# A change to a kernel

A Trainium2 kernel in raw Bass. Each change is traced through the code before it is run; then its result is given, and at the end why.

## The inputs

From the reference program:

~~~python
D_MODEL = 1024
BATCH = 1
SEQ = 512
DEPTH = 1
MIX_WIDTH = D_MODEL
MOBA_HEADS = 4
MOBA_WIDTH = MIX_WIDTH // 4
MOBA_DH = MOBA_WIDTH // MOBA_HEADS
MOBA_BLOCK = 256
MOBA_TOPK = 3
MOBA_Q_CHUNK = 16
MLSTM_HEADS = 4
MLSTM_WIDTH = MIX_WIDTH // 2
MLSTM_DV = MLSTM_WIDTH // MLSTM_HEADS
MLSTM_DQK = MLSTM_DV // 2
MLSTM_CHUNK = 64
MLSTM_CONV = 4
NSA_HEADS = 4
NSA_WIDTH = MIX_WIDTH - MOBA_WIDTH - MLSTM_WIDTH
NSA_DH = NSA_WIDTH // NSA_HEADS
NSA_CMP_LEN = 32
NSA_CMP_STRIDE = 16
NSA_CMP_HIDDEN = 256
NSA_SEL_BLOCK = 64
NSA_TOPN = 8
NSA_WINDOW = 512
NSA_Q_CHUNK = 64
D_FF = 4 * D_MODEL
NORM_EPS = 1e-6
NEG_INF = -1e30
IN_SPLITS = (
    MOBA_WIDTH, MOBA_WIDTH, MOBA_WIDTH,
    MLSTM_HEADS * MLSTM_DQK, MLSTM_HEADS * MLSTM_DQK,
    MLSTM_WIDTH, MLSTM_WIDTH,
    MLSTM_HEADS, MLSTM_HEADS,
    NSA_WIDTH,
    NSA_DH, NSA_DH, NSA_DH, NSA_DH, NSA_DH, NSA_DH,
    3 * NSA_HEADS,
)
D_IN = sum(IN_SPLITS)
kernel_name = 'hybrid_moba_mlstm_nsa_trunk'
def setup_inputs(seed: int = 0) -> dict:
    key = jax.random.key(seed)
    ks = jax.random.split(key, 14)
    f32 = jnp.float32
    def normal(k, shape, scale):
        return jax.random.normal(k, shape, f32) * scale
    qk_width = 2 * MLSTM_HEADS * MLSTM_DQK
    i_bias = normal(ks[5], (DEPTH, MLSTM_HEADS), 0.1)
    f_bias = jnp.linspace(3.0, 6.0, MLSTM_HEADS, dtype=f32)[None, :] + normal(ks[6], (DEPTH, MLSTM_HEADS), 0.1)
    return {
        'x': normal(ks[0], (BATCH, SEQ, D_MODEL), 1.0),
        'norm_g': 1.0 + normal(ks[1], (DEPTH, 4, D_MODEL), 0.02),
        'w_in': normal(ks[2], (DEPTH, D_MODEL, D_IN), D_MODEL ** -0.5),
        'mlstm_conv_w': normal(ks[3], (DEPTH, MLSTM_CONV, qk_width), MLSTM_CONV ** -0.5),
        'mlstm_conv_b': normal(ks[4], (DEPTH, qk_width), 0.02),
        'mlstm_gate_b': jnp.stack([i_bias, f_bias], axis=1),
        'nsa_cmp_pe': normal(ks[7], (DEPTH, 2, NSA_CMP_LEN, NSA_DH), 0.02),
        'nsa_cmp_w1': normal(ks[8], (DEPTH, 2, NSA_CMP_LEN * NSA_DH, NSA_CMP_HIDDEN), (NSA_CMP_LEN * NSA_DH) ** -0.5),
        'nsa_cmp_w2': normal(ks[9], (DEPTH, 2, NSA_CMP_HIDDEN, NSA_DH), NSA_CMP_HIDDEN ** -0.5),
        'head_g': 1.0 + normal(ks[10], (DEPTH, MIX_WIDTH), 0.02),
        'w_out': normal(ks[11], (DEPTH, MIX_WIDTH, D_MODEL), MIX_WIDTH ** -0.5),
        'w_mlp1': normal(ks[12], (DEPTH, D_MODEL, D_FF), D_MODEL ** -0.5),
        'w_mlp2': normal(ks[13], (DEPTH, D_FF, D_MODEL), D_FF ** -0.5),
    }
def setup_inputs(seed=0):
    import zlib
    import numpy as np
    out = dict(_drawn_inputs(seed))
    spreads = {}
    factors = {'mlstm_conv_b': 7.032, 'nsa_cmp_pe': 5.116, 'head_g': 3.844}
    for name, (base, spread) in spreads.items():
        noise = np.random.default_rng([zlib.crc32(name.encode()), seed]).standard_normal(out[name].shape)
        drawn = base * np.exp(spread * noise) if base else spread * noise
        out[name] = jnp.asarray(drawn.astype(out[name].dtype))
    for name, factor in factors.items():
        out[name] = (out[name] * factor).astype(out[name].dtype)
    return out
~~~

## The kernel

This version passes the check below. Parts that the changes do not touch are left out, as marked.

~~~python
from contextlib import ExitStack
import concourse.bass as bass
from concourse import mybir
ALU = mybir.AluOpType
ACT = mybir.ActivationFunctionType
AX = mybir.AxisListType
F32 = mybir.dt.float32
F32R = mybir.dt.float32r
BF16 = mybir.dt.bfloat16
I32 = mybir.dt.int32
P = 128
SEQ = 512
D = 1024
NT = SEQ // P
NC = D // P
DH = 64
DV = 128
HEADS = 4
FF = 4 * D
# ... lines 20 to 22 left out
NCMP = (SEQ - CMP_LEN) // CMP_STRIDE + 1
NP_ = NCMP + 1
MQ, MK, MV, LQ, LK, LV, LO, LI, LF, NQ, KC, VC, KSL, VSL, KWN, VWN, NG, DIN = (
    0, 256, 512, 768, 1024, 1280, 1792, 2304, 2308, 2312, 2568, 2632, 2696, 2760, 2824, 2888, 2952, 2964)
# ... lines 27 to 44 stand in the diff
NU = NT * len(PAIRS)
ML_UNITS = [(p, i) for p in range(2) for i in range(NT)]
ML_BANK = [2, 0]
S_BANK = [2, 3, 0, 1, 7]
# ... lines 49 to 61 left out
PRODUCTS = [(0, 2, True), (3, 4, True), (4, 2, False), (6, 4, False), (5, 2, False), (2, 4, True), (1, 2, False)]
# ... lines 63 to 77 left out
SLOT = {s: n for n, s in enumerate(SLOTS)}
SLOT0 = C_MLP - (C_WO - C_CMP)
def by_sums(n):
    return SLOTS[n][0] == "down" and SLOTS[n][1] < LAST and SLOTS[n][2] in SUM_SLOTS
POOL_SLOTS = [n for n in range(1, len(SLOTS)) if not by_sums(n)]
SUMS = [n for n in range(len(SLOTS)) if by_sums(n)]
def ring_slot(c):
# ... lines 85 to 91 stand in the diff
def split_no(c):
    return c if c < C_CMP else c - (C_WO - C_CMP)
def build(nc, x, norm_g, w_in, conv_w, conv_b, gate_b, cmp_pe, cmp_w1, cmp_w2, head_g, w_out, w1, w2, out):
    ctx = ExitStack()
    with ctx:
        base = (nc.sbuf_base + 63) // 64 * 64
        cursor = [base]
        def at(name, shape, dt, offset):
            return nc.alloc_sbuf_tensor_at(name, shape, dt, offset=offset)
        def put(name, shape, dt):
            size = 2 if dt == BF16 else 4
            for d in shape[1:]:
                size *= d
            size = (size + 63) // 64 * 64
            cursor[0] += size
            return at(name, shape, dt, cursor[0] - size)
        raw = [put(f"raw{r}", [P, CHUNK], F32) for r in range(RAW)]
        ring_h = [put(f"ring_h{r}", [P, CHUNK], F32R) for r in range(3)]
        ring_l = [put(f"ring_l{r}", [P, CHUNK], F32R) for r in range(3)]
        o_xt = cursor[0]
        xT_h = put("xT_h", [P, NC, SEQ], F32R)
        xT_l = put("xT_l", [P, NC, SEQ], F32R)
# ... lines 114 to 117 left out
        xres = put("xres", [P, NT, D], F32)
        gain_a = put("gain_a", [P, D], F32)
        ident = put("ident", [P, P], F32)
        zero1 = put("zero1", [P, 1], F32)
        eps1 = put("eps1", [P, 1], F32)
        stat = put("stat", [P, 256], F32)
# ... lines 124 to 150 left out
        lv1 = at("lv1", [P, NT, HEADS, DV + 1], F32, o_a)
# ... lines 152 to 155 left out
        o_m = o_a + 32896
        mqT = at("mqT", [P, 2, SEQ], F32, o_m)
        mkT = at("mkT", [P, 2, SEQ], F32, o_m + 4096)
        nqT = at("nqT", [P, 2, SEQ], F32, o_m + 8192)
        gain_b = at("gain_b", [P, D], F32, o_m + 8192)
        mq_lo, mk_lo = at("mq_lo", [P, 2, SEQ], F32R, o_m), at("mk_lo", [P, 2, SEQ], F32R, o_m + 4096)
        nk_lo = at("nk_lo", [P, 2, SEQ], F32R, o_m + 12288)
        kselT = at("kselT", [P, SEQ], F32, o_m + 12288)
        kwinT = at("kwinT", [P, SEQ], F32, o_m + 14336)
        zB = at("zB", [P, NT, BN], F32, o_m + 16384)
        hid = at("hid", [P, NT, HEADS, DV + 1], F32, o_m + 22848)
        mq_st = at("mq_st", [P, HEADS, SEQ], F32R, o_m + 22848)
        o_p = o_m + 31104
        probs = at("probs", [P, 3, SEQ], F32, o_p)
# ... lines 170 to 175 stand in the diff
        ysq = at("ysq", [P, SEQ], F32, o_p + 10240)
        junk = at("junk", [P, D], F32, o_p + 8192)
        o_r = o_p + 12288
        g_row = at("g_row", [HEADS, 3, SEQ], F32, o_r)
        m_split = at("m_split", [HEADS, 2, SEQ], F32R, o_r)
        nq_lo = at("nq_lo", [P, 2, SEQ], F32R, o_r)
        mk_st = [at("mk_st0", [P, 2, SEQ], F32R, o_m + 8192), at("mk_st1", [P, 2, SEQ], F32R, o_r)]
        mk_odd = [at("mk_odd0", [P, SEQ], F32R, o_cg), at("mk_odd1", [P, SEQ], F32R, o_r + 4096)]
        junk_w = at("junk_w", [P, D], F32, o_m)
# ... lines 185 to 200 left out
        ps = ctx.enter_context(nc.psum_tensor("ps", [P, 8, 512], F32))
        SS_X, SS_ML, SS_NSA, SS_MB, SS_O, SS_X1, SS_Y = 0, 4, 20, 36, 52, 56, 60
        R_X, R_ML, R_NSA, R_MB, R_O, R_X1, R_Y = 68, 72, 88, 104, 120, 124, 128
        NMAX, RSUM, WK, ROOT = 132, 180, 228, 244
        BASE = 4
        def half_rows(m):
            return slice(DH * m, DH * m + DH)
# ... lines 208 to 211 left out
        def block_of(grid_, odd, i, j):
            if odd:
                return grid_[:, i, j, :]
            up = slice(i.start + 1, i.stop + 1) if isinstance(i, slice) else i + 1
            return grid_[:, j, up, :]
        def sem(name):
# ... lines 218 to 224 stand in the diff
        mq_hi, mq_lo_ready, mk_hi, mk_lo_ready = (sem(n) for n in ("mq_hi", "mq_lo_ready", "mk_hi", "mk_lo_ready"))
        nq_in, mk_in, mq_in = sem("nq_in"), [sem("mk_in0"), sem("mk_in1")], [sem("mq_in0"), sem("mq_in1")]
        ml_in = [sem("ml_in0"), sem("ml_in1")]
        dup_in = sem("dup_in")
        stored = sem("stored")
        consts = sem("consts")
        hi_done, lo_done = sem("hi_done"), sem("lo_done")
        part_used, cmp_used = sem("part_used"), sem("cmp_used")
        x_sq, hn_ready, xt_done, xh_ready, xl_ready = (sem(n) for n in
                                                      ("x_sq", "hn_ready", "xt_done", "xh_ready", "xl_ready"))
        lo_first = sem("lo_first")
# ... lines 236 to 238 left out
        job_done = sem("job_done")
        read_v, read_a = sem("read_v"), sem("read_a")
# ... lines 241 to 265 left out
        sum_ready, sum_lo = sem("sum_ready"), sem("sum_lo")
        down_done, acc_ready, y_sq, res_ready = sem("down_done"), sem("acc_ready"), sem("y_sq"), sem("res_ready")
        base_ready = sem("base_ready")
        yg_ready = sem("yg_ready")
# ... lines 270 to 276 stand in the diff
                return job_done, {C_B + 1: J_B + 4, C_LQ: J_CONV + 2, C_LK: J_CONV + 4, C_LO + 1: J_LO + 4,
                                  C_KVS: J_KS + 1, C_NQ: J_NQ + 2, C_LV + 1: J_LV + 4, C_MQ: J_MQ + 2,
                                  C_MK: J_MK + 2}[c]
            return wo_done, {C_WO + 2: 7, C_WO + 3: 8}[c]
        def slot_free(n):
            if n < 8:
                return released(C_WO + n // 2)
# ... lines 284 to 337 left out
        def size(c):
            n = chunk_parts(c)[0]
            return n * (4 if n > 256 else 8)
        def grid(t, c):
            n = chunk_parts(c)[0]
            return t[:, 0:size(c)].rearrange("p (k n) -> p k n", n=n)
        block = ctx.enter_context(nc.Block())
        @block.sync
        def _(sp):
            def load_chunk(c):
                if c == C_CMP + 2:
                    sp.wait_ge(silu_done, 4)
                elif c == C_CMP + 3:
                    pass
                elif C_WO <= c < C_WO + RAW:
                    sp.wait_ge(cmp_used, c - C_WO + 1)
                elif c >= RAW:
# ... lines 355 to 360 stand in the diff
                for j, ((n0, n), src) in enumerate(parts):
                    if C_CMP <= c < C_WO:
                        dst = view[DH * j:DH * j + DH, :, :]
                    elif C_WO <= c:
                        kk = src.shape[1]
                        dst = view[:, k0:k0 + kk, :]
                        k0 += kk
                    else:
                        dst = view[:, :, n0:n0 + n]
                    sp.dma_start(dst, src).then_inc(raw_in[raw_slot(c)], 16)
# ... lines 371 to 377 stand in the diff
            load_x(2)
            load_x(3)
            sp.dma_start(rows[0:16, :], conv_w[0].rearrange("k (c p) -> (k c) p", p=P)).then_inc(small_in, 16)
            sp.dma_start(rows[16:20, :], conv_b[0].rearrange("(c p) -> c p", p=P)).then_inc(small_in, 16)
            sp.dma_start(rows[20:28, :], head_g[0].rearrange("(c p) -> c p", p=P)).then_inc(small_in, 16)
            sp.dma_start(pe_rows[:].rearrange("l (j d) -> l j d", j=2), cmp_pe[0].rearrange("j l d -> l j d")).then_inc(small_in, 16)
            with nc.allow_non_contiguous_dma(reason="eight gate biases"):
                sp.dma_start(gb[:], gate_b[0].rearrange("j h -> h j")).then_inc(small_in, 16)
            load_chunk(2)
            for s in range(2):
                sp.dma_start(w2k[:, :, s, :], cmp_w2[0, 0].rearrange("(t p) d -> p t d", p=P)).then_inc(small_in, 16)
            sp.dma_start(w2v[:], cmp_w2[0, 1].rearrange("(t p) d -> p t d", p=P)).then_inc(small_in, 16)
            for c in CHUNK_ORDER[3:]:
                if c == C_WO:
                    sp.wait_ge(hn_ready, NT)
                    sp.dma_start(gain_a[:], norm_g[0, 1:2, :].to_broadcast([P, D])).then_inc(gain1_in, 16)
                if c == C_WO + 2:
                    for h in range(HEADS):
                        p, m = divmod(h, 2)
                        sp.wait_ge(nq_lo_ready, h + 1)
                        sp.dma_start(nq_st[half_rows(1 - m), h, :].bitcast(F32), nq_lo[half_rows(m), p, :].bitcast(F32)).then_inc(nq_in, 16)
                load_chunk(c)
            def load_up(q):
                if q < 2:
                    sp.wait_ge(lo_done, split_no(C_MLP - 2 + q) + 1)
                else:
                    for j in range(2):
                        sp.wait_ge(*slot_low(SLOT["up", 2 * (q - 2) + j]))
                sp.dma_start(raw[q % 2][:].rearrange("p (k n) -> p k n", k=8),
                             w1[0, :, 2 * P * q:2 * P * (q + 1)].rearrange("(k p) n -> p k n", p=P)).then_inc(raw_in[q % 2], 16)
            def load_down(b):
                if b == 0:
                    sp.wait_ge(hmt_done, 2 * NT)
                else:
                    sp.wait_ge(*slot_low(SLOT["down", b - 1, 5]))
                    sp.wait_ge(*slot_low(SLOT["down", b - 1, 4]))
                    sp.wait_ge(sum_ready, 4 * b)
                src = w2[0, 512 * b:512 * b + 512, :].rearrange("(q f p) n -> p q f n", q=2, f=2)
                for j in range(2):
                    dst, part = (raw_d[:, j], src[:, j]) if b == LAST else (raw_d[:, :, j], src[:, :, j])
                    sp.dma_start(dst.rearrange("p a n c -> p a (n c)"), part).then_inc(d_in[j], 16)
            for kind, h in MB_ORDER:
                p, m = divmod(h, 2)
                if kind == "k":
                    sp.wait_ge(mk_hi, h + 1)
                    sp.dma_start(mk_st[p][half_rows(1 - m), m, :].bitcast(F32),
                                 mk_st[p][half_rows(m), m, :].bitcast(F32)).then_inc(mk_in[p], 16)
                    if m == 1:
                        sp.wait_ge(mk_lo_ready, 2 * p + 2)
# ... lines 427 to 429 left out
                else:
                    sp.wait_ge(mq_lo_ready, h + 1)
# ... lines 432 to 434 left out
            sp.wait_ge(s_done, 2 * NU)
            sp.dma_start(gain_b[:], norm_g[0, 2:3, :].to_broadcast([P, D])).then_inc(gain2_in, 16)
# ... lines 437 to 445 left out
            sp.wait_ge(*slot_low(SLOT["down", LAST - 1, 2]))
            sp.dma_start(gain_a[:], norm_g[0, 3:4, :].to_broadcast([P, D])).then_inc(gain3_in, 16)
            for t in range(NT):
                for k, half in enumerate((1, 0)):
                    sp.wait_ge(res_ready, 2 * t + k + 1)
                    h0 = 512 * half
                    sp.dma_start(out[0, t * P:(t + 1) * P, h0:h0 + 512], xres[:, t, h0:h0 + 512]).then_inc(stored, 16)
            sp.wait_ge(stored, 16 * 2 * NT)
        def raw_full(c):
            return 16 * sum(len(chunk_parts(k)[1]) for k in range(c + 1) if raw_slot(k) == raw_slot(c))
        @block.gpsimd
        def _(pool):
            nc.gpsimd.memset(ident[:], 0.0).then_inc(consts, 1)
# ... lines 459 to 480 left out
            def low_half(c):
                pool.wait_ge(hi_done, split_no(c) + 1)
# ... lines 483 to 491 left out
            def nq_low(h):
                r = half_rows(h % 2)
                pool.wait_ge(nq_hi, h + 1)
                nc.gpsimd.tensor_tensor(nq_lo[r, h // 2, :], nqT[r, h // 2, :], nq_st[r, h, :].bitcast(F32),
                                        ALU.subtract).then_inc(nq_lo_ready, 1)
                pool.wait_ge(nq_lo_ready, h + 1)
            for h in range(HEADS):
                if h == 2:
                    pool.wait_ge(job_done, J_MB + HEADS)
# ... lines 501 to 530 left out
            pool.wait_ge(lo_done, split_no(C_WO) + 2)
# ... lines 532 to 551 left out
            nc.gpsimd.tensor_tensor(yn, yn, rn, ALU.mult).then_inc(nsa_y, 1)
            for n in POOL_SLOTS:
                pool.wait_ge(hi_done, SLOT0 + n + 1)
# ... lines 555 to 558 left out
                nc.gpsimd.tensor_tensor(slot(ring_l, n), slot_source(n), slot(ring_h, n).bitcast(F32),
                                        ALU.subtract).then_inc(lo_done, 1)
            pool.wait_ge(gain3_in, 16)
            for t in range(NT):
                pool.wait_ge(acc_ready, PER_STRASSEN * LAST + 2 * t + 1)
                nc.gpsimd.tensor_tensor(yg[:, t, :], y[:, t, 0:512], gain_a[:, 0:512], ALU.mult).then_inc(yg_ready, 1)
        @block.scalar
        def _(act):
            def high_half(c):
                act.wait_ge(raw_in[c % RAW], raw_full(c))
                if c == C_WO + 3:
                    act.wait_ge(ml_o, len(ML_UNITS))
                elif c >= 3:
                    act.wait_ge(*released(ring_previous(c)))
                n, r = size(c), ring_slot(c)
                nc.scalar.activation(ring_h[r][:, 0:n], raw[c % RAW][:, 0:n], ACT.Copy).then_inc(hi_done, 1)
            act.wait_ge(eps_set, 1)
            nc.scalar.activation(stat[:, ROOT + 8:ROOT + 9], eps1[:], ACT.Sqrt)
            def root(ss, r, beside=eps1[:]):
                nc.scalar.activation(stat[:, r:r + 1], stat[:, ss:ss + 1], ACT.Sqrt, scale=1.0 / D,
                                     bias=beside).then_inc(root_done, 1)
            def x_root(t):
                act.wait_ge(x_in[t], 16)
                nc.scalar.activation(junk[:], xres[:, t, :], ACT.Square,
                                     accum_out=stat[:, SS_X + t:SS_X + t + 1]).then_inc(x_sq, 1)
# ... lines 584 to 606 stand in the diff
                    act.wait_ge(params_ready, 1)
                nc.scalar.activation(qkT[:, n, :], ps[:, (J_CONV + n) % 8, :], ACT.Identity,
                                     scale=cols[:, 12 + n:13 + n], bias=cols[:, 16 + n:17 + n]).then_inc(conv_lin, 1)
            def conv_sigmoid(n):
                act.wait_ge(conv_acc, n + 1)
                nc.scalar.activation(sig[:, n % 2, :], qkT[:, n, :], ACT.Sigmoid).then_inc(conv_sig, 1)
            for n in range(4):
                conv_linear(n)
# ... lines 615 to 630 stand in the diff
            nc.scalar.activation(g_row[:, 0, :], g_row[:, 0, :], ACT.Exp, scale=-1.0).then_inc(lf_step, 1)
            act.wait_ge(lf_step, 2)
            nc.scalar.activation(g_row[:, 0, :], g_row[:, 0, :], ACT.Ln, bias=1.0).then_inc(lf_ready, 1)
            act.wait_ge(job_done, J_KV + 1)
            act.wait_ge(params_ready, 2)
            nc.scalar.activation(blk[:, :, NCMP], peT[:], ACT.Copy).then_inc(blk_ready, 1)
            for a in range(2):
                src = ps[:, J_KV % 8, :].rearrange("p (n b) -> p b n", b=16)[:, :, a:a + NCMP]
                last = nc.scalar.activation(blk[:, 16 * a:16 * a + 16, 0:NCMP], src, ACT.Copy)
                last.then_inc(read_a if a else blk_ready, 1)
            act.wait_ge(job_done, J_KS + 1)
            nc.scalar.activation(kselT[0:DH, :], ps[0:DH, J_KS % 8, :], ACT.Copy).then_inc(ks_ready, 1)
            nc.scalar.activation(kwinT[DH:P, :], ps[DH:P, J_KS % 8, :], ACT.Copy).then_inc(read_a, 1)
            act.wait_ge(ks_ready, 1)
# ... lines 645 to 652 stand in the diff
            act.wait_ge(job_done, J_GC + 1)
# ... lines 654 to 660 stand in the diff
                nc.scalar.activation(mqT[:, p, :], ps[:, (J_MQ + p) % 8, :], ACT.Copy, scale=DH ** -0.5).then_inc(read_a, 1)
            act.wait_ge(job_done, J_MK + 2)
            act.wait_ge(dup_in, 32)
            for k, keys_ in enumerate((kselT, kwinT)):
                nc.scalar.activation(nk_st[:, k, :], keys_[:], ACT.Copy).then_inc(nk_hi, 1)
            def nq_high(h):
                r = half_rows(h % 2)
                nc.scalar.activation(nq_st[r, h, :], nqT[r, h // 2, :], ACT.Copy).then_inc(nq_hi, 1)
            act.wait_ge(gcol_ready, 1)
            for h in range(HEADS):
                if h == 2:
                    act.wait_ge(read_a, reads(J_NQ + 1)[1])
                    nq_high(0)
                    nq_high(1)
                act.wait_ge(job_done, J_MB + h + 1)
# ... lines 676 to 680 left out
                act.wait_ge(read_a, reads(J_MB + h)[1])
                nc.scalar.activation(zero1[:], zero1[:], ACT.Copy).then_inc(w_exp, 1)
            nq_high(2)
            nq_high(3)
            def ml_evict(u):
                p, i = ML_UNITS[u]
                act.wait_ge(ml_o, u + 1)
                nc.scalar.activation(hid[:, i, 2 * p:2 * p + 2, :],
                                     ps[:, 7 - u % 2, :].rearrange("p (m d) -> p m d", m=2)[:, :, 0:DV + 1],
                                     ACT.Copy).then_inc(ml_used, 1)
            def ml_squares(u):
                p, i = ML_UNITS[u]
                act.wait_ge(ml_used, u + 1)
                for m in range(2):
# ... lines 695 to 698 left out
                    nc.scalar.activation(junkb[:, 0:DV], hid[:, i, h, 0:DV], ACT.Square,
                                         accum_out=stat[:, c:c + 1]).then_inc(ml_ss, 1)
            def moba_high(n):
# ... lines 702 to 704 left out
                if kind == "k":
                    if h == 0:
                        act.wait_ge(cs_done, 1)
                        act.wait_ge(read_v, reads(J_MK + 1)[1])
                    if h == 2:
                        act.wait_ge(co_done, 2)
                    nc.scalar.activation(mk_st[p][r, m, :], mkT[r, p, :], ACT.Copy).then_inc(mk_hi, 1)
                else:
                    if h == 0:
                        act.wait_ge(ml_y, 2)
                        act.wait_ge(read_a, reads(J_MQ + 1)[1])
                    nc.scalar.activation(mq_st[r, h, :], mqT[r, p, :], ACT.Copy).then_inc(mq_hi, 1)
            for u in range(len(ML_UNITS)):
# ... lines 718 to 722 left out
                if u == 3:
                    act.wait_ge(kv_cmp, 1)
                    nc.scalar.activation(kcT[:], ps[:, 4, 0:NP_], ACT.Copy).then_inc(kc_ready, 1)
# ... lines 726 to 734 left out
            def exp(s):
# ... lines 736 to 739 left out
                nc.scalar.activation(probs[:, s % 3, 0:w], ps[:, S_BANK[s % 5], 0:w], ACT.Exp,
                                     bias=stat[:, NMAX + s:NMAX + s + 1],
                                     accum_out=stat[:, RSUM + s:RSUM + s + 1]).then_inc(p_ready, 1)
            def copy_t(u):
# ... lines 744 to 747 left out
                nc.scalar.activation(block_of(pT[:, g % 2], 1, i, slice(0, i + 1)),
                                     ps[:, 5, 0:(i + 1) * P].rearrange("p (j q) -> p j q", q=P), ACT.Copy).then_inc(pt_a, 1)
            def copy_o(g):
# ... lines 751 to 753 left out
                nc.scalar.activation(oT[:], ps[:, O_BANK[g], :], ACT.Copy).then_inc(ot_ready, 1)
# ... lines 755 to 850 left out
            def a_high(q):
# ... lines 852 to 854 left out
                nc.scalar.activation(a_h[:, q % 2, 0:3], squares_of(q)[:, 1:4, :], ACT.Copy).then_inc(ah_ready, 1)
            def a_sum_high(q):
                nc.scalar.activation(a_h[:, q % 2, 3:7], a_sum[q % 2][:], ACT.Copy).then_inc(sh_ready, 1)
# ... lines 858 to 915 left out
            for f in range(FB):
                nc.scalar.activation(last_h[:, f, :], ps[:, up_bank(FB * LAST + f), :], ACT.Copy).then_inc(ah_ready, 1)
            for j in range(4):
                down_high(LAST, j)
            for t in range(NT):
                for e in range(2):
# ... lines 922 to 925 left out
                    nc.scalar.activation(raw[0][:, 0:512], y[:, t, 512 * e:512 * e + 512], ACT.Square,
                                         accum_out=stat[:, cc:cc + 1]).then_inc(y_sq, 1)
# ... lines 928 to 931 left out
        def _(dve):
# ... lines 933 to 942 left out
            def rsqrt_step(r):
                v, a, yv = wide[:, 0:16], wide[:, 16:32], stat[:, r:r + 16]
                link(nc.vector.tensor_tensor(a, yv, yv, ALU.mult))
                link(nc.vector.tensor_tensor(a, a, v, ALU.mult))
                return nc.vector.scalar_tensor_tensor(yv, a, 1.5, yv, ALU.add, ALU.mult)
# ... lines 948 to 952 left out
            def rsqrt1(ss, r, root, n, offset=-0.5 * EPS):
                v, a, yv = stat[:, WK:WK + 1], stat[:, WK + 8:WK + 9], stat[:, r:r + 1]
                dve.wait_ge(root_done, n)
                link(nc.vector.tensor_scalar(v, stat[:, ss:ss + 1], -0.5 / D, offset, ALU.mult, ALU.add))
                link(nc.vector.reciprocal(yv, stat[:, root:root + 1]))
# ... lines 958 to 993 stand in the diff
            dve.wait_ge(params_t, 1)
            nc.vector.tensor_copy(cols[:], ps[:, PARAM_BANK, 0:28]).then_inc(params_ready, 1)
            nc.vector.tensor_copy(peT[:], ps[:, PARAM_BANK, 64:96]).then_inc(params_ready, 1)
            def silu(n):
                dve.wait_ge(conv_sig, n + 1)
                nc.vector.scalar_tensor_tensor(qkT[:, n, :], qkT[:, n, :], 1.0 if n < 2 else DH ** -0.5,
                                               sig[:, n % 2, :], ALU.mult, ALU.mult).then_inc(silu_done, 1)
            for n in range(4):
                dve.wait_ge(conv_lin, n + 1)
                for back in (1, 2, 3):
# ... lines 1004 to 1008 left out
                    else:
                        ins.then_inc(read_v, 1)
                dve.wait_ge(read_v, reads(J_CONV + n)[1])
                nc.vector.tensor_copy(stat[:, WK:WK + 1], stat[:, WK:WK + 1]).then_inc(conv_acc, 1)
# ... lines 1013 to 1020 left out
            dve.wait_ge(job_done, J_LI + 1)
            nc.vector.scalar_tensor_tensor(g_row[:, 1, :], ps[0:HEADS, J_LI % 8, :], gb[:, 0:1], g_row[:, 0, :],
                                           ALU.add, ALU.subtract).then_inc(read_v, 1)
            dve.wait_ge(read_v, reads(J_LI)[1])
            link(nc.vector.tensor_tensor_scan(g_row[:, 2, :], g_row[:, 1, :], g_row[:, 1, :], 0.0, ALU.max, ALU.max))
            nc.vector.tensor_tensor(g_row[:, 0, :], g_row[:, 0, :], g_row[:, 2, :], ALU.add).then_inc(read_v, 1)
            dve.wait_ge(consts, 2)
            nc.vector.tensor_reduce(fold[:], ident[:].rearrange("p (g n) -> p n g", n=NP_), AX.X, ALU.add
                                    ).then_inc(fold_ready, 1)
            dve.wait_ge(job_done, J_GC + 1)
# ... lines 1031 to 1040 stand in the diff
            for k, keys_ in enumerate((kselT, kwinT)):
                dve.wait_ge(nk_hi, k + 1)
                nc.vector.tensor_tensor(nk_lo[:, k, :], keys_[:], nk_st[:, k, :].bitcast(F32), ALU.subtract).then_inc(nk_lo_ready, 1)
            dve.wait_ge(job_done, J_H + 1)
            for j in range(2):
                last = nc.vector.tensor_copy(hsb[:, j, :], ps[:, CMP_BANK[j], 0:CMP_HID])
            last.then_inc(read_v, 1)
            dve.wait_ge(job_done, J_H + 2)
            nc.vector.tensor_copy(cg[:, 0], ps[:, HT_BANK, 0:4 * NP_].rearrange("p (t n) -> p t n", t=2)).then_inc(read_v, 1)
            def gelu():
                dve.wait_ge(read_v, READER.count("v"))
# ... lines 1052 to 1056 left out
                nc.vector.tensor_tensor(cg[:, 2], cg[:, 2], cg[:, 1], ALU.mult).then_inc(gelu_arg, 1)
# ... lines 1058 to 1091 left out
            def cmp_probs():
# ... lines 1093 to 1098 left out
                nc.vector.tensor_tensor(cv, cv, wide[:, 32:48].rearrange("p (a o) -> p a o", o=1).to_broadcast([P, 16, NP_]),
                                        ALU.mult).then_inc(cs_ready, 1)
# ... lines 1101 to 1115 left out
            for u, (p, i) in enumerate(ML_UNITS):
                w = (i + 1) * P
                for m in range(2):
# ... lines 1119 to 1123 left out
                    nc.vector.tensor_tensor(probsT[:, s % 3, 0:w].rearrange("p (j t) -> p j t", t=P),
                                            ps[:, ML_BANK[u % 2] + m, 0:w].rearrange("p (j t) -> p j t", t=P),
                                            block_of(W[:, h // 2], h % 2, i, slice(0, i + 1)), ALU.mult).then_inc(ml_p, 1)
# ... lines 1127 to 1310 left out
            def a_low(q):
# ... lines 1312 to 1315 left out
                nc.vector.tensor_tensor(a_l[:, q % 2, 3:7], a_sum[q % 2][:], a_h[:, q % 2, 3:7].bitcast(F32),
                                        ALU.subtract).then_inc(al_ready, 1)
# ... lines 1318 to 1334 left out
            def b_sum_low(b, k):
                n = SLOT["down", b, SUM_SLOTS[k]]
                dve.wait_ge(hi_done, SLOT0 + n + 1)
                nc.vector.tensor_tensor(slot(ring_l, n), slot_source(n), slot(ring_h, n).bitcast(F32),
                                        ALU.subtract).then_inc(sum_lo, 1)
# ... lines 1340 to 1358 left out
            for b in range(LAST):
# ... lines 1360 to 1377 left out
                for k in range(7):
# ... lines 1379 to 1391 left out
                    if b == LAST - 1 and 1 <= k <= 4:
                        f = k - 1
                        dve.wait_ge(ah_ready, 2 * LAST + f + 1)
                        nc.vector.tensor_tensor(last_l[:, f, :], ps[:, up_bank(FB * LAST + f), :], last_h[:, f, :].bitcast(F32),
                                                ALU.subtract).then_inc(al_ready, 1)
# ... lines 1397 to 1405 left out
        def _(pe):
            def mm3(o, sh, sl, mh, ml, start, stop):
                nc.tensor.matmul(o, sh, mh, start=start, stop=False)
                nc.tensor.matmul(o, sh, ml, start=False, stop=False)
                return nc.tensor.matmul(o, sl, mh, start=False, stop=stop)
            def bank_free(n):
                if n >= 8:
                    pe.wait_ge(*reads(n - 8))
            def chunk(c):
                pe.wait_ge(lo_done, split_no(c) + 1)
                if c in SHARED:
                    pe.wait_ge(lo_first, SHARED.index(c) + 1)
                r = ring_slot(c)
                return grid(ring_h[r], c), grid(ring_l[r], c)
# ... lines 1420 to 1437 stand in the diff
                        elif t == NT - 1:
                            last.then_inc(part_used, 1)
                        if q == 0 and t < NT - 1:
                            x_transposes(t + 1)
            def token_group(j0, c0, n):
                for q in range(2):
                    wh, wl = chunk(c0 + q)
                    for t in range(NT):
                        if q == 0:
                            bank_free(j0 + t)
                        for k in range(4):
                            kk = 4 * q + k
                            last = mm3(ps[:, (j0 + t) % 8, 0:n], xT_h[:, kk, t * P:(t + 1) * P], xT_l[:, kk, t * P:(t + 1) * P],
                                       wh[:, k, :], wl[:, k, :], kk == 0, kk == NC - 1)
                        if q == 1:
                            last.then_inc(job_done, 1)
                        elif t == NT - 1:
                            last.then_inc(part_used, 1)
            def feature_group(j0, c):
# ... lines 1457 to 1477 stand in the diff
                    last = nc.tensor.transpose(ps[0:HEADS, job % 8, t * P:(t + 1) * P], zB[:, t, b0:b0 + HEADS], ident[:])
                last.then_inc(job_done, 1)
            feature_group(J_KV, C_KVS)
            feature_group(J_NQ, C_NQ)
            bank_free(J_GC)
            pe.wait_ge(read_v, reads(J_LF)[1])
            for k, r in enumerate((1, 0)):
                for t in range(NT):
# ... lines 1486 to 1492 stand in the diff
                bank_free(J_MB + h)
                if h == 0:
                    pe.wait_ge(m_ready, 2)
                nc.tensor.matmul(ps[:, (J_MB + h) % 8, :], sel[:, h, :], m_split[:, 0, :], start=True, stop=False)
                nc.tensor.matmul(ps[:, (J_MB + h) % 8, :], sel[:, h, :], m_split[:, 1, :], start=False, stop=True).then_inc(job_done, 1)
            pe.wait_ge(*reads(J_MQ))
            pe.wait_ge(*reads(J_MQ + 1))
            pe.wait_ge(blk_ready, 2)
            pe.wait_ge(*reads(J_KV))
            for q in range(4):
                c = C_CMP + q
                pe.wait_ge(raw_in[raw_slot(c)], raw_full(c))
# ... lines 1505 to 1512 left out
                last.then_inc(job_done if q == 3 else cmp_used, 1)
# ... lines 1514 to 1523 left out
            def ml_values(u):
                p, i = ML_UNITS[u]
                pe.wait_ge(ml_p, 2 * u + 2)
                if u == 1:
                    pe.wait_ge(*reads(J_MB + HEADS - 1))
# ... lines 1529 to 1560 left out
            pe.wait_ge(*reads(J_MK + 1))
            pe.wait_ge(*reads(J_MB))
            ml_scores(0)
            pe.wait_ge(*reads(J_MB + 1))
            pe.wait_ge(read_v, reads(J_H)[1])
# ... lines 1566 to 1571 left out
            last.then_inc(job_done, 1)
# ... lines 1573 to 1677 left out
            def project(t, half, k_lo, k_hi):
                for k in range(k_lo, k_hi):
                    kset, kk = divmod(k, 4)
                    wh, wl = grid(ring_h[ring_slot(C_WO + 2 * kset + half)], C_WO), grid(ring_l[ring_slot(C_WO + 2 * kset + half)], C_WO)
# ... lines 1682 to 1734 left out
            def up_part(f, t0, t1):
                wh, wl = mlp_slot(SLOT["up", f])
# ... lines 1737 to 1744 left out
            def product(b, k, s, wh, wl):
                a, _, fresh = PRODUCTS[k]
# ... lines 1747 to 1757 left out
            def down(b):
                pe.wait_ge(al_ready, 2 * b + 2)
                for k in range(7):
                    wh, wl = mlp_slot(SLOT["down", b, k])
                    for s in range(2):
                        product(b, k, s, wh, wl)
            def down_last():
                slots = [mlp_slot(SLOT["down", LAST, j]) for j in range(4)]
                pe.wait_ge(al_ready, 2 * LAST + FB)
                for t in range(NT):
                    if t >= 2:
                        pe.wait_ge(acc_ready, PER_STRASSEN * (LAST - 1) + (12 if t == 2 else 14))
                    for e in range(2):
                        for f in range(FB):
                            wh, wl = slots[2 * e + f // 2]
# ... lines 1773 to 1808 left out
~~~

## The check

Each version is built for the chip and then run in the instruction-level simulator with its race detector on. The run must end, and the outputs must be finite and agree with the reference within bounds. A version can fail by a data race, a semaphore race, a deadlock, NaN or inf, wrong values, a read of memory that it has not written, or a refusal by the build. The simulator fills memory that was never written with NaN and refuses most reads of bytes that still belong to an earlier tile. The race detector takes semaphore waits and drains, with what follows from them, as order. Queue order serves between TensorE's matmuls and transposes, except in the row-tile case below; on another engine it does not order a compute instruction's write after an earlier compute instruction's read, whatever the distance. It also counts as data races, when nothing orders them, two engines on one PSUM bank and 32-partition quadrant, reads included; two matmuls from different row tiles of one tiling mode into one bank and quadrant; and two Pool instructions in which different Q7 cores both read or both write the same 16 partitions, the cores being counted from each operand's start partition. A wait on an engine's compute instruction covers its earlier compute instructions. Most reads of SBUF or PSUM bytes last written under another tensor's name are refused, padding included.

## Change 1, to the kernel above

~~~diff
--- before.py
+++ after.py
@@ -27,18 +27,19 @@
 BV, BS, BW, BG, BI, BF, BN = 0, 256, 320, 384, 396, 400, 404
 CHUNK = 2048
 RAW = 2
-C_B, C_LQ, C_LK, C_LO, C_KVS, C_NQ, C_LV, C_MQ, C_MK, C_CMP, C_WO, C_MLP = 0, 2, 3, 4, 6, 7, 8, 10, 11, 12, 16, 20
+C_LV, C_B, C_LQ, C_LK, C_LO, C_KVS, C_NQ, C_MQ, C_MK, C_CMP, C_WO, C_MLP = 0, 2, 4, 5, 6, 8, 9, 10, 11, 12, 16, 20
 FB = 4
 NB = FF // P // FB
-J_B, J_CONV, J_LO, J_LI, J_LF, J_KV, J_KS, J_NQ, J_GC, J_LV, J_MQ, J_MK, J_MB, J_H = (
-    0, 4, 8, 12, 13, 14, 15, 16, 18, 19, 23, 25, 27, 31)
+J_LV, J_B, J_CONV, J_LO, J_LI, J_LF, J_KV, J_KS, J_NQ, J_GC, J_MQ, J_MK, J_MB, J_H = (
+    0, 4, 8, 12, 16, 17, 18, 19, 20, 22, 23, 25, 27, 31)
 NJOB = 33
 HT_BANK = 4
-PARAM_BANK = 7
-READER = "vvvv" "vvvv" "aaaa" "v" "v" "a" "a" "aa" "a" "vvvv" "aa" "vv" "aaaa" "vv"
+PARAM_BANK = 3
+X_BANK = [4, 2, 4, 6]
+READER = "vvvv" "vvvv" "vvvv" "aaaa" "v" "v" "a" "a" "aa" "a" "aa" "vv" "aaaa" "vv"
 K_ORDER = [2, 3, 4, 5, 6, 7, 0, 1]
 PAIRS = [("sel", 0), ("sel", 1), ("win", 0), ("win", 1), ("moba", 0), ("moba", 1)]
-SHARED = (0, 1)
+SHARED = ()
 CHUNK_ORDER = [*range(C_MQ), C_CMP + 2, C_CMP + 3, *range(C_MQ, C_CMP + 2), *range(C_WO, C_MLP)]
 CMP_BANK = [7, 0]
 N_NSA = 4
@@ -85,7 +86,7 @@
     return c % 3 if c < C_CMP else [1, 2, 0, 3][(c - C_WO) % 4]
 def ring_previous(c):
     if C_WO <= c < C_WO + 3:
-        return [C_MQ, C_MK, C_LV + 1][c - C_WO]
+        return [C_MQ, C_MK, C_NQ][c - C_WO]
     return c - 3 if c < C_CMP else c - 4
 def raw_slot(c):
     return {C_CMP + 2: 2, C_CMP + 3: 3}.get(c, c % RAW)
@@ -170,6 +171,8 @@
         probsT = at("probsT", [P, 3, SEQ], F32, o_p + 6144)
         sig = at("sig", [P, 2, SEQ], F32, o_p)
         oT = at("oT", [P, SEQ], F32, o_p + 6144)
+        ones_row = at("ones_row", [1, P], F32, o_p)
+        xf = at("xf", [P, NC, P], F32, o_m + 4096)
         blk = at("blk", [P, CMP_LEN, NP_], F32, o_p + 8192)
         raw += [at("raw2", [P, CHUNK], F32, o_p), at("raw3", [P, CHUNK], F32, o_m + 22848)]
         work = at("work", [P, SEQ], F32, o_p + 8192)
@@ -218,7 +221,9 @@
             return ctx.enter_context(nc.semaphore(name))
         x_in = [sem(f"x_in{t}") for t in range(NT)]
         small_in = sem("small_in")
-        gain0_in = sem("gain0_in")
+        gain0_in, gain0_wide, ones_set = sem("gain0_in"), sem("gain0_wide"), sem("ones_set")
+        first_y, first_t, first_used = sem("first_y"), sem("first_t"), sem("first_used")
+        xf_low, xf_high = sem("xf_low"), sem("xf_high")
         gain1_in, gain2_in, gain3_in = sem("gain1_in"), sem("gain2_in"), sem("gain3_in")
         raw_in = [sem(f"raw_in{r}") for r in range(RAW + 2)]
         nq_hi, nq_lo_ready, nk_hi, nk_lo_ready = (sem(n) for n in ("nq_hi", "nq_lo_ready", "nk_hi", "nk_lo_ready"))
@@ -270,7 +275,7 @@
         def reads(n):
             return (read_v if READER[n] == "v" else read_a), READER[:n + 1].count(READER[n])
         def released(c):
-            inside = [C_B, C_LO, C_LV, C_WO, C_WO + 1]
+            inside = [C_LV, C_B, C_LO, C_WO, C_WO + 1]
             if c in inside:
                 return part_used, inside.index(c) + 1
             if c < C_WO:
@@ -355,6 +360,10 @@
                     sp.wait_ge(lo_done, split_no(c - RAW) + 1)
                     if c - RAW in SHARED and raw_slot(c) < RAW:
                         sp.wait_ge(lo_first, SHARED.index(c - RAW) + 1)
+                    if c == 2:
+                        sp.wait_ge(first_used, 1)
+                    if c == 3:
+                        sp.wait_ge(job_done, J_LV + 1)
                 view = grid(raw[raw_slot(c)], c)
                 parts = chunk_parts(c)[1]
                 k0 = 0
@@ -371,7 +380,6 @@
             def load_x(t):
                 sp.dma_start(xres[:, t, :], x[0, t * P:(t + 1) * P, :]).then_inc(x_in[t], 16)
             load_x(0)
-            sp.dma_start(gain_a[:], norm_g[0, 0:1, :].to_broadcast([P, D])).then_inc(gain0_in, 16)
             load_chunk(0)
             load_x(1)
             load_chunk(1)
@@ -584,23 +592,32 @@
                 act.wait_ge(x_sq, t + 1)
                 root(SS_X + t, ROOT + t)
             def x_high(t):
-                act.wait_ge(xt_done, t + 1)
+                if t:
+                    act.wait_ge(xt_done, t)
+                else:
+                    act.wait_ge(first_t, 2)
                 for b in range(2):
+                    if t == 0 and b == 1:
+                        act.wait_ge(xf_high, 1)
                     nc.scalar.activation(xT_h[:, 4 * b:4 * b + 4, t * P:(t + 1) * P],
-                                         ps[:, 2 * t + b, :].rearrange("p (c q) -> p c q", c=4),
+                                         ps[:, X_BANK[t] + b, :].rearrange("p (c q) -> p c q", c=4),
                                          ACT.Copy).then_inc(xh_ready, 1)
+            act.dma_start(gain_a[0:1, :], norm_g[0, 0:1, :]).then_inc(gain0_in, 16)
             x_root(0)
+            act.wait_ge(first_t, 1)
+            nc.scalar.activation(xf[:, 0:4, :], ps[:, X_BANK[0], :].rearrange("p (c q) -> p c q", c=4), ACT.Copy).then_inc(xf_low, 1)
+            x_root(1)
             high_half(0)
             x_high(0)
-            x_root(1)
             high_half(1)
+            x_high(1)
             x_root(2)
-            x_high(1)
             x_root(3)
             x_high(2)
             high_half(2)
             x_high(3)
-            high_half(3)
+            for c in (3, 4, 5, 6):
+                high_half(c)
             def conv_linear(n):
                 act.wait_ge(job_done, J_CONV + n + 1)
                 if n == 0:
@@ -615,16 +632,15 @@
                 if n >= 1:
                     conv_sigmoid(n - 1)
                 if n == 1:
-                    high_half(4)
+                    high_half(7)
             conv_sigmoid(3)
-            high_half(5)
-            act.wait_ge(read_v, J_B + NT)
+            act.wait_ge(*reads(J_B + NT - 1))
             nc.scalar.activation(gt[:], zB[:, :, BG:BG + 12], ACT.Sigmoid).then_inc(gates_ready, 1)
-            high_half(6)
+            high_half(8)
             for t in range(NT):
                 act.wait_ge(job_done, J_LO + t + 1)
                 nc.scalar.activation(y[:, t, 256:768], ps[:, (J_LO + t) % 8, :], ACT.Sigmoid).then_inc(read_a, 1)
-            high_half(7)
+            high_half(9)
             act.wait_ge(job_done, J_LF + 1)
             nc.scalar.activation(g_row[:, 0, :], ps[0:HEADS, J_LF % 8, :], ACT.Abs, bias=gb[:, 1:2]).then_inc(lf_step, 1)
             act.wait_ge(lf_step, 1)
@@ -645,8 +661,7 @@
             act.dma_start(kselT[DH:P, :], kselT[0:DH, :]).then_inc(dup_in, 16)
             act.wait_ge(read_a, reads(J_KS)[1])
             act.dma_start(kwinT[0:DH, :], kwinT[DH:P, :]).then_inc(dup_in, 16)
-            high_half(8)
-            high_half(9)
+            high_half(10)
             for p in range(2):
                 act.wait_ge(job_done, J_NQ + p + 1)
                 nc.scalar.activation(nqT[:, p, :], ps[:, (J_NQ + p) % 8, :], ACT.Copy, scale=DH ** -0.5).then_inc(read_a, 1)
@@ -654,7 +669,6 @@
             nc.scalar.activation(gcol[:].rearrange("p t h -> p (t h)"), ps[:, J_GC % 8, 0:16], ACT.Copy).then_inc(gcol_ready, 1)
             nc.scalar.activation(emc[:].rearrange("p t h -> p (t h)"), ps[:, J_GC % 8, 16:32], ACT.Exp,
                                  scale=-1.0).then_inc(read_a, 1)
-            high_half(10)
             high_half(11)
             for p in range(2):
                 act.wait_ge(job_done, J_MQ + p + 1)
@@ -958,36 +972,41 @@
                 link(nc.vector.scalar_tensor_tensor(a, yv, v, yv, ALU.mult, ALU.mult))
                 return nc.vector.scalar_tensor_tensor(yv, a, 1.5, yv, ALU.add, ALU.mult)
             nc.vector.memset(eps1[:], EPS).then_inc(eps_set, 1)
+            nc.vector.memset(ones_row[:], 1.0).then_inc(ones_set, 1)
             link(nc.vector.memset(lv1[:, :, :, DV:DV + 1], 1.0))
             def normalise(t):
                 link(rsqrt1(SS_X + t, R_X + t, ROOT + t, t + 1))
                 if t == 0:
-                    dve.wait_ge(gain0_in, 16)
-                nc.vector.scalar_tensor_tensor(y[:, t, :], xres[:, t, :], stat[:, R_X + t:R_X + t + 1], gain_a[:],
-                                               ALU.mult, ALU.mult).then_inc(hn_ready, 1)
-            def chunk_low(c):
-                dve.wait_ge(hi_done, split_no(c) + 1)
-                n = size(c) // 2
-                r = ring_slot(c)
-                nc.vector.tensor_tensor(ring_l[r][:, 0:n], raw[c % RAW][:, 0:n], ring_h[r][:, 0:n].bitcast(F32),
-                                        ALU.subtract).then_inc(lo_first, 1)
+                    dve.wait_ge(gain0_wide, 1)
+                    for b in range(2):
+                        n = slice(512 * b, 512 * b + 512)
+                        nc.vector.scalar_tensor_tensor(y[:, 0, n], xres[:, 0, n], stat[:, R_X:R_X + 1], ps[:, 6 + b, :],
+                                                       ALU.mult, ALU.mult).then_inc(hn_ready if b else first_y, 1)
+                else:
+                    nc.vector.scalar_tensor_tensor(y[:, t, :], xres[:, t, :], stat[:, R_X + t:R_X + t + 1],
+                                                   ps[:, 6:8, :].rearrange("p b n -> p (b n)"),
+                                                   ALU.mult, ALU.mult).then_inc(hn_ready, 1)
             def x_low(t):
                 for b in range(2):
                     dve.wait_ge(xh_ready, 2 * t + b + 1)
                     nc.vector.tensor_tensor(xT_l[:, 4 * b:4 * b + 4, t * P:(t + 1) * P],
-                                            ps[:, 2 * t + b, :].rearrange("p (c q) -> p c q", c=4),
+                                            ps[:, X_BANK[t] + b, :].rearrange("p (c q) -> p c q", c=4),
                                             xT_h[:, 4 * b:4 * b + 4, t * P:(t + 1) * P].bitcast(F32),
                                             ALU.subtract).then_inc(xl_ready, 1)
             normalise(0)
-            chunk_low(0)
+            dve.wait_ge(first_t, 2)
+            nc.vector.tensor_copy(xf[:, 4:8, :], ps[:, X_BANK[0] + 1, :].rearrange("p (c q) -> p c q", c=4)).then_inc(xf_high, 1)
+            normalise(1)
             x_low(0)
-            normalise(1)
-            chunk_low(1)
+            x_low(1)
             normalise(2)
-            x_low(1)
             normalise(3)
             x_low(2)
             x_low(3)
+            for t in range(NT):
+                dve.wait_ge(job_done, J_LV + t + 1)
+                nc.vector.tensor_copy(lv1[:, t, :, 0:DV], ps[:, (J_LV + t) % 8, :].rearrange("p (h d) -> p h d", h=HEADS)
+                                      ).then_inc(read_v, 1)
             for t in range(NT):
                 dve.wait_ge(job_done, J_B + t + 1)
                 nc.vector.tensor_copy(zB[:, t, :], ps[:, (J_B + t) % 8, 0:BN]).then_inc(read_v, 1)
@@ -1031,10 +1050,6 @@
             nc.vector.tensor_copy(m_split[:, 0, :], g_row[:, 2, :]).then_inc(m_ready, 1)
             dve.wait_ge(m_ready, 1)
             nc.vector.tensor_tensor(m_split[:, 1, :], g_row[:, 2, :], m_split[:, 0, :].bitcast(F32), ALU.subtract).then_inc(m_ready, 1)
-            for t in range(NT):
-                dve.wait_ge(job_done, J_LV + t + 1)
-                nc.vector.tensor_copy(lv1[:, t, :, 0:DV], ps[:, (J_LV + t) % 8, :].rearrange("p (h d) -> p h d", h=HEADS)
-                                      ).then_inc(read_v, 1)
             for p in range(2):
                 dve.wait_ge(job_done, J_MK + p + 1)
                 nc.vector.tensor_copy(mkT[:, p, :], ps[:, (J_MK + p) % 8, :]).then_inc(read_v, 1)
@@ -1420,18 +1435,42 @@
             def x_transposes(t):
                 pe.wait_ge(hn_ready, t + 1)
                 for c in range(NC):
-                    last = nc.tensor.transpose(ps[:, 2 * t + c // 4, (c % 4) * P:(c % 4) * P + P], y[:, t, c * P:(c + 1) * P], ident[:])
+                    last = nc.tensor.transpose(ps[:, X_BANK[t] + c // 4, (c % 4) * P:(c % 4) * P + P], y[:, t, c * P:(c + 1) * P], ident[:])
                 last.then_inc(xt_done, 1)
+            def warm(n):
+                for _ in range(n):
+                    nc.tensor.transpose(ps[:, 0, 0:P], ident[:], ident[:])
             def first_group():
                 pe.wait_ge(consts, 2)
-                x_transposes(0)
-                for t in range(NT):
+                warm(8)
+                pe.wait_ge(ones_set, 1)
+                pe.wait_ge(gain0_in, 16)
+                for b in range(2):
+                    last = nc.tensor.matmul(ps[:, 6 + b, :], ones_row[:], gain_a[0:1, 512 * b:512 * b + 512], start=True, stop=True)
+                last.then_inc(gain0_wide, 1)
+                warm(3)
+                for b in range(2):
+                    pe.wait_ge(hn_ready if b else first_y, 1)
+                    for c in range(4):
+                        last = nc.tensor.transpose(ps[:, X_BANK[0] + b, c * P:c * P + P], y[:, 0, (4 * b + c) * P:(4 * b + c + 1) * P], ident[:])
+                    last.then_inc(first_t, 1)
+                for q in range(2):
+                    pe.wait_ge(xf_high if q else xf_low, 1)
+                    pe.wait_ge(raw_in[q], raw_full(C_LV + q))
+                    w = grid(raw[q], C_LV + q)
+                    for k in range(4):
+                        last = nc.tensor.matmul(ps[:, J_LV % 8, :], xf[:, 4 * q + k, :], w[:, k, :], start=(q == 0 and k == 0),
+                                                stop=(q == 1 and k == 3))
+                    last.then_inc(job_done if q else first_used, 1)
+                    if q == 0:
+                        x_transposes(1)
+                for t in range(1, NT):
                     pe.wait_ge(xl_ready, 2 * t + 2)
                     for q in range(2):
-                        wh, wl = chunk(C_B + q)
+                        wh, wl = chunk(C_LV + q)
                         for k in range(4):
                             kk = 4 * q + k
-                            last = mm3(ps[:, (J_B + t) % 8, 0:BN], xT_h[:, kk, t * P:(t + 1) * P], xT_l[:, kk, t * P:(t + 1) * P],
+                            last = mm3(ps[:, (J_LV + t) % 8, :], xT_h[:, kk, t * P:(t + 1) * P], xT_l[:, kk, t * P:(t + 1) * P],
                                        wh[:, k, :], wl[:, k, :], kk == 0, kk == NC - 1)
                         if q == 1:
                             last.then_inc(job_done, 1)
@@ -1457,21 +1496,23 @@
                 wh, wl = chunk(c)
                 for j in range(2):
                     bank_free(j0 + j)
-                    if j0 + j == PARAM_BANK:
+                    if j0 + j == J_CONV + PARAM_BANK:
                         pe.wait_ge(params_ready, 2)
                     for k in range(NC):
                         last = mm3(ps[:, (j0 + j) % 8, :], wh[:, k, j * P:(j + 1) * P], wl[:, k, j * P:(j + 1) * P],
                                    xT_h[:, k, :], xT_l[:, k, :], k == 0, k == NC - 1)
                     last.then_inc(job_done, 1)
             first_group()
+            token_group(J_B, C_B, BN)
             pe.wait_ge(consts, 13)
             pe.wait_ge(small_in, 16 * 8)
+            pe.wait_ge(*reads(J_LV + PARAM_BANK))
             nc.tensor.transpose(ps[:, PARAM_BANK, 0:28], rows[:], ident[0:28, 0:28])
             nc.tensor.transpose(ps[:, PARAM_BANK, 64:96], pe_rows[:], ident[0:32, 0:32]).then_inc(params_t, 1)
             feature_group(J_CONV, C_LQ)
             feature_group(J_CONV + 2, C_LK)
             token_group(J_LO, C_LO, 512)
-            pe.wait_ge(read_v, J_B + NT)
+            pe.wait_ge(*reads(J_B + NT - 1))
             for job, b0 in ((J_LI, BI), (J_LF, BF)):
                 bank_free(job)
                 for t in range(NT):
@@ -1486,7 +1527,6 @@
                     c = 16 * k + HEADS * t
                     last = nc.tensor.transpose(ps[:, J_GC % 8, c:c + HEADS], g_row[:, r, t * P:(t + 1) * P], ident[0:HEADS, 0:HEADS])
             last.then_inc(job_done, 1)
-            token_group(J_LV, C_LV, 512)
             feature_group(J_MQ, C_MQ)
             feature_group(J_MK, C_MK)
             for h in range(HEADS):
~~~

### Trace

1. Hunks in order.
- Constants: LV becomes chunks 0–1 and jobs 0–3. B is chunks 2–3, jobs 4–7; CONV 8–11, LO 12–15, LI 16, LF 17, KV 18, KS 19, NQ 20–21, GC 22. MQ 23 onward keeps its numbers. PARAM_BANK is 3, X_BANK is [4,2,4,6], READER is reordered, SHARED is empty.
- `ring_previous`: C_NQ replaces C_LV+1.
- New tensors `ones_row` (o_p) and `xf` (o_m+4096, 4096 bytes).
- Seven new semaphores; `released` list reordered.
- SP: extra waits for chunks 2 and 3; the gain broadcast DMA is removed.
- ACT: one-row gain DMA, `xf_low` copy, `x_high` banks, `high_half` calls moved.
- DVE: `ones_row` memset, gain read from PSUM banks 6–7, `chunk_low` removed, `xf_high` copy, LV copies moved forward.
- PE: `warm`, gain matmul, fp32 group for token tile 0, LV first, then B, new parameter waits.

2. READER. Its groups give LV 0–3 v, B 4–7 v, CONV 8–11 v, LO a, LI and LF v, KV, KS, NQ, GC, MQ a, MK v, MB a, H v: 33 entries, equal to NJOB. Do DVE's `read_v` increments follow that order? DVE does LV (1–4), zB (5–8), conv (9–12), LI 13, LF 14, then MK 15–16 and H 17–18. They match. `act.wait_ge(*reads(J_B + NT - 1))` is read_v 8, the last zB copy. The old literal J_B+NT would also be 8.

3. Gain broadcast. Who writes `gain_a[0:1]` before PE reads it? `act.dma_start(gain_a[0:1, :], ...)` increments gain0_in by 16, and PE waits for 16. `ones_row` is memset by DVE; PE waits ones_set 1. The matmul is K=1, M=128, N=512 fp32 into one bank each, legal sizes. DVE waits gain0_wide 1 before reading banks 6 and 7. The Skill's PSUM page allows a VectorE instruction one PSUM tensor input; here in0 is `xres` in SBUF and only in1 is PSUM. The tile 1–3 form reads 1024 contiguous words over two banks. The later full load into `gain_a` waits `hn_ready, NT`, which follows gain0_wide, so PE's read is ordered before it.

4. hn_ready. Tile 0 increments first_y for half 0 and hn_ready for half 1; tiles 1–3 give hn_ready 2, 3, 4. PE's tile 0 waits first_y 1, then hn_ready 1; `x_transposes(t)` waits t+1. xt_done counts only tiles 1–3, and `x_high(t)` waits t for those. Counts agree.

5. Banks of tile 0: 4 and 5. PE writes bank 4 (first_t 1); ACT copies it to `xf`. PE writes bank 5 (first_t 2); DVE copies it (xf_high). Could ACT and DVE meet in bank 5? `if t == 0 and b == 1: act.wait_ge(xf_high, 1)` closes it. DVE's `x_low(0)` waits xh_ready 1 and 2, so ACT has left each bank.

6. Reuse of banks 4–7 and 2–3.
- `x_transposes(1)` writes banks 2–3, unused before.
- At t=1 PE waits xl_ready 4, so x_low(0) and x_low(1) are complete; x_transposes(2) may then overwrite 4–5, and earlier reads by ACT and DVE of those banks are covered.
- At t=2 xl_ready 6 holds; LV job 2 writes bank 2, free since xl_ready 4. x_transposes(3) into 6–7 waits hn_ready 4, so normalise(3), the last gain reader, is done.
- At t=3 xl_ready 8 holds; B jobs 4–7 then need no `bank_free`, since banks 4–7 were all drained by x_low(2) and x_low(3).

Warm transposes write bank 0 before its first group; nobody reads them, and PE order serves there, with a later full-array `start=True`.

7. The fp32 group. `w = grid(raw[q], C_LV + q)`, n=512, four k blocks of 512 words, matching chunk size 2048. `xf[:, 0:4]` is ACT's, `xf[:, 4:8]` DVE's; PE waits xf_low then xf_high. q=0 starts, x_transposes(1) goes to other banks, q=1 closes: bank 0 is not cleared in between. Does SP overwrite raw under PE? Chunk 2 (raw 0) waits lo_done 1 and first_used 1; chunk 3 (raw 1) waits lo_done 2 and job_done 1. Those increments follow PE's raw_in waits as well, so no later DMA increment can satisfy them.

8. The empty SHARED. The removed `chunk_low` was DVE's half of chunks 0 and 1. Who writes it now? Pool's `low_half` body is left out. `chunk` and `load_chunk` test membership in SHARED, which suggests the same there, but this cannot be settled from printed lines.

9. Start-up deadlock. ACT: root 0, xf_low (first_t 1), root 1, high 0, x_high(0), high 1, x_high(1), root 2, root 3, x_high(2), high 2, x_high(3). DVE normalise(0) needs root 0 and gain0_wide, and PE needs nothing from DVE before that except ones_set. normalise(1) needs root 1, which sits behind first_t 1 only. PE's x_transposes(1) then gets hn_ready 2. x_low(1) needs x_high(1), which has xt_done 1. normalise(2) and (3) need roots 2 and 3, which ACT issues before waiting on xt_done 2. high 2 needs chunk 2, behind first_used and lo_done 1, both earlier. No cycle.

10. Ring release. high 3 needs released(0), part_used 1, from t=3, q=0. high 4 needs job_done 4; high 5 part_used 2; high 6 job_done 8; high 7 job_done 10, placed after conv_linear(1), which itself needs job_done 10. high 8 needs 12, high 9 part_used 3 after the LO reads, high 10 job_done 16, high 11 job_done 20. For C_WO..C_WO+2 the ring slots are 1, 2, 0, and chunks 10, 11, 9 used 1, 2, 0 last: C_NQ = 9 is right. SP needs silu_done 4 only after loading chunks 0–9; conv needs chunks 4–5. No cycle.

11. Later banks. PARAM_BANK 3 is used after `reads(J_LV + PARAM_BANK)`, read_v 4; job 11 waits params_ready. KV 18 and KS 19 wait for conv 10 and 11; NQ and GC for LO; MQ for LO+3 and LI; MK for LF and KV; MB 27–30 (banks 3–6) for KS, NQ, NQ+1, GC. All go through `bank_free`. H stays on banks 7 and 0, guarded by the MQ reads.

12. Overlays. `ones_row` shares bytes with `sig`, `probs` and raw2. The first conv sigmoid follows job_done, which follows PE's gain matmul. `xf` shares bytes with `mkT`, written after the MK jobs, and `junk` starts at o_p+8192, clear of `ones_row`. Could `rows`, `y` or `qkT` lie in o_m+4096..8192? Their placements are left out. `lv1` is filled earlier now, but its column of ones was already set at start and had to survive at every 516 bytes, so a large early tenant there is unlikely.

13. DVE neighbours. normalise(2) and normalise(3) now run back to back and share WK columns. Is a write unordered after a read? Each `rsqrt1` operation reading WK is wrapped in `link`, the last by `link(rsqrt1(...))`, and the apply reads only R_X. If `link` (body left out) waits for completion, as its use implies, it closes.

14. Weighing. No fault found on the printed lines. Riskiest new access: PE's direct read of raw 0 and 1 while SP refills them, closed by `sp.wait_ge(first_used, 1)` and `sp.wait_ge(job_done, J_LV + 1)`. Remaining doubt lies in the unseen `low_half` body and the unseen placements. The forecast is that the version passes.

Verdict before the run: it passes the check (chance of passing: 84 in 100).

### Result

The version passed the check.

## Why change 1 passed

A near version failed with a data race:

~~~text
PsumBankConflict: PSUM bank conflict (core 0): Activation READ(ps) and the earlier DVE READ(ps) both use PSUM bank 5, partitions 0-31, and nothing orders them: the earlier instruction is DVE instruction #10 and engine Activation is only synchronized with DVE instructions through #9.
Prior Instruction I-1701 : DVE TensorCopy wait:S[first_t]>=2 out=[dt.float32@xf_115_set+512:[[1024, 128], [1, 512]]] in=[dt.float32@ps_set+2560:[[4096, 128], [1, 512]]]  update:S[xf_high]++1
[cut]
~~~

From that version to this one:

~~~diff
--- before.py
+++ after.py
@@ -598,4 +598,6 @@
                     act.wait_ge(first_t, 2)
                 for b in range(2):
+                    if t == 0 and b == 1:
+                        act.wait_ge(xf_high, 1)
                     nc.scalar.activation(xT_h[:, 4 * b:4 * b + 4, t * P:(t + 1) * P],
                                          ps[:, X_BANK[t] + b, :].rearrange("p (c q) -> p c q", c=4),
~~~

The most fragile place is PSUM bank 5 (`X_BANK[0] + 1`), which now has two readers with one trigger. On DVE, `dve.wait_ge(first_t, 2)` precedes the copy into `xf[:, 4:8, :]`, which increments `xf_high`. On ACT, `x_high(0)` waits for the same `first_t` 2 and reads bank 4, then bank 5. Nothing else orders the bank-5 reads.

The line `if t == 0 and b == 1: act.wait_ge(xf_high, 1)` makes ACT wait until that copy completes. Bank 4 needs no such line: ACT takes both early reads of it. DVE's later `x_low(0)` reads follow `xh_ready` 1 and 2.

The near version lacks only that wait. Its message names the pair: an Activation read and DVE I-1701, `wait:S[first_t]>=2`, input offset 2560 = 5 × 512, output in `xf`, update `xf_high`, with ACT synchronized with DVE only through #9.

The rule, that two engines on one bank and quadrant conflict even when both read, comes from the message; the Trainium skill's PSUM page agrees, reporting ScalarE-read with VectorE-read as a measured collision. Before the change bank 5 belonged to another tile, and DVE read each transposed bank only after ACT's `xh_ready`.

The trace in hindsight. Step 5 decided it: it asked whether ACT and DVE meet in bank 5 and quoted the line that the near version lacks. Step 9 says root 1 "sits behind first_t 1 only"; `x_root(1)` also waits `x_in[1]` 16 and `x_sq` 2. SP issues `load_x(1)` behind no wait on that path, so no cycle follows. Step 14 ranked the raw refill as riskiest; the near run broke at step 5's place instead. Steps 8 (`low_half`), 12 (placements, with "unlikely" a guess) and 13 (`link`) rested on left-out lines; the pass settles those doubts for the simulator, not for the chip.

To carry over. When a change adds a second engine as reader of a PSUM bank, check that a completion wait orders the two reads, because waiting on the same producer does not, and on trn2 reads on one bank and quadrant collide too.
